# A change to a kernel

A Trainium2 kernel in Tile. Each change is traced through the code before it is run; then its result is given, and at the end why.

## The inputs

From the reference program:

~~~python
D_MODEL = 1024
BATCH = 1
SEQ = 1024
DEPTH = 1
MIX_WIDTH = D_MODEL
ATTN_WIDTH = MIX_WIDTH // 2
CONV_WIDTH = MIX_WIDTH - ATTN_WIDTH
HEAD_DIM = 64
N_HEADS = ATTN_WIDTH // HEAD_DIM
DILATED_PATTERNS = ((128, 1), (512, 4), (2048, 16))
CONV_KERNEL = 31
N_EXPERTS = 16
CAPACITY_FACTOR = 2
D_FF_EXPERT = 2816
ROPE_THETA = 10000.0
EPS = 1e-6
NEG_INF = -1e30
IN_COLS = 3 * ATTN_WIDTH + 2 * CONV_WIDTH
kernel_name = "hybrid_dilated_attn_conformer_ec_moe"
_drawn_inputs = setup_inputs
def setup_inputs(seed: int = 0) -> dict:
    key = jax.random.key(seed)
    ks = jax.random.split(key, 16)
    f32 = jnp.float32
    nrm = lambda k, shape, scale: jax.random.normal(k, shape, f32) * scale
    return {
        "x": jax.random.normal(ks[0], (BATCH, SEQ, D_MODEL), f32),
        "norm1_g": 1.0 + nrm(ks[1], (D_MODEL,), 0.02),
        "w_in": nrm(ks[2], (D_MODEL, IN_COLS), D_MODEL ** -0.5),
        "q_norm_g": 1.0 + nrm(ks[3], (HEAD_DIM,), 0.02),
        "k_norm_g": 1.0 + nrm(ks[4], (HEAD_DIM,), 0.02),
        "conv_dw_w": nrm(ks[5], (CONV_KERNEL, CONV_WIDTH), CONV_KERNEL ** -0.5),
        "conv_dw_b": nrm(ks[6], (CONV_WIDTH,), 0.01),
        "conv_ln_g": 1.0 + nrm(ks[7], (CONV_WIDTH,), 0.02),
        "conv_ln_b": nrm(ks[8], (CONV_WIDTH,), 0.01),
        "w_out": nrm(ks[9], (MIX_WIDTH, D_MODEL), MIX_WIDTH ** -0.5),
        "norm2_g": 1.0 + nrm(ks[10], (D_MODEL,), 0.02),
        "w_router": nrm(ks[11], (D_MODEL, N_EXPERTS), D_MODEL ** -0.5),
        "w1": nrm(ks[12], (N_EXPERTS, D_MODEL, D_FF_EXPERT), D_MODEL ** -0.5),
        "w3": nrm(ks[13], (N_EXPERTS, D_MODEL, D_FF_EXPERT), D_MODEL ** -0.5),
        "w2": nrm(ks[14], (N_EXPERTS, D_FF_EXPERT, D_MODEL), D_FF_EXPERT ** -0.5),
    }
def setup_inputs(seed=0):
    import zlib
    import numpy as np
    out = dict(_drawn_inputs(seed))
    spreads = {}
    factors = {'norm1_g': 4.393,
     'q_norm_g': 8.0,
     'k_norm_g': 8.0,
     'conv_dw_b': 5.033,
     'conv_ln_g': 4.456,
     'conv_ln_b': 8.0,
     'norm2_g': 3.995}
    for name, (base, spread) in spreads.items():
        noise = np.random.default_rng([zlib.crc32(name.encode()), seed]).standard_normal(out[name].shape)
        drawn = base * np.exp(spread * noise) if base else spread * noise
        out[name] = __import__('jax').numpy.asarray(drawn.astype(out[name].dtype))
    for name, factor in factors.items():
        out[name] = (out[name] * factor).astype(out[name].dtype)
    return out
~~~

## The kernel

This version passes the check below. Parts that the changes do not touch are left out, as marked.

~~~python
import itertools
import math
from collections import deque
from contextlib import ExitStack
from functools import partial
import numpy as np
import concourse.bass as bass
import concourse.tile as tile
from concourse import mybir
from concourse.masks import make_identity
F32 = mybir.dt.float32
F32R = mybir.dt.float32r
I32 = mybir.dt.int32
U32 = mybir.dt.uint32
BF16 = mybir.dt.bfloat16
AF = mybir.ActivationFunctionType
ALU = mybir.AluOpType
AX = mybir.AxisListType
P = 128
S = 1024
D = 1024
H = 8
HD = 64
NE = 16
CAP = 128
FF = 2816
EPS = 1e-6
NEG = -1.0e30
TAPS = 31
PADC = 15
VW = 130
NT = S // P
NTILE = 11
VTAPS = (13, 7)
GC = 0
DR = ([0, 1] * 6, 1, 5, 3, [0, 1] * 6)
LOADS = {1: 2, 4: 6}
FA, FQ, FV = (5, 6), ((7, 4, 1), (5, 4, 1)), (6, 6, 3, 0)
def build(ctx, tc, nc, I, out, dbg=None, stop=None):
    dbg = dbg or {}
    V, A, G, T = nc.vector, nc.scalar, nc.gpsimd, nc.tensor
    slots = ctx.enter_context(tc.tile_pool(name="slots", bufs=1))
    small = ctx.enter_context(tc.tile_pool(name="small", bufs=1))
    dram = ctx.enter_context(tc.tile_pool(name="dram", bufs=1, space=bass.MemoryType.DRAM))
    uid = [0]
    def nm(s):
        uid[0] += 1
        return f"{s}_{uid[0]}"
    def slot(i, shape, dt=F32, name="t"):
        return slots.tile([P] + list(shape), dt, tag=f"s{i}", name=nm(name))
    def wide(i, shape, dt=F32, name="b"):
        return slots.tile([P] + list(shape), dt, tag=f"b{i}", name=nm(name))
    def sm(shape, dt=F32, name="c", tag="", bufs=None):
        return small.tile(list(shape), dt, name=nm(name), tag=tag or nm(name), bufs=bufs)
    banks = {}
    def psS(name="S"):
        return banks["S"].tile([P, 2, 512], F32, tag="S", name=nm(name))
    def psA(name="A"):
        return banks["pool"].tile([P, 512], F32, tag="A", name=nm(name))
    def psB(name="B"):
        return banks["pool"].tile([P, 512], F32, tag="B", name=nm(name))
    def psC(name="C"):
        return banks["pool"].tile([P, 2, 512], F32, tag="C", name=nm(name))
    def psT(name="T"):
        return banks["pool"].tile([P, 512], F32, tag="T", name=nm(name))
    def psM(name="M"):
        return banks["pool"].tile([P, 512], F32, tag="M", name=nm(name))
    def psum_pool(name):
        return tc.tile_pool(name=name, bufs=2, space=bass.MemoryType.PSUM)
    def mm3(ps, xh, xl, wh, wl, start, stop_):
        T.matmul(ps, xh, wh, start=start, stop=False)
        T.matmul(ps, xh, wl, start=False, stop=False)
        T.matmul(ps, xl, wh, start=False, stop=stop_)
    def rsqrt(x, n, name):
        r = None
        for r in rsqrt_steps(x, n, name):
            pass
        return r
    def rsqrt_steps(x, n, name):
        r = sm([P, n], F32, name + "r", tag=name + "r", bufs=2)
        a = sm([P, n], F32, name + "a", tag=name + "a", bufs=2)
        V.tensor_scalar(a.bitcast(I32), x.bitcast(I32), 1, None, op0=ALU.logical_shift_right)
        yield r
        V.tensor_scalar(r.bitcast(I32), a.bitcast(I32), -1.0, float(0x5F3759DF), op0=ALU.mult, op1=ALU.add)
        for _ in range(3):
            yield r
            V.tensor_tensor(a, r, r, op=ALU.mult)
            yield r
            V.scalar_tensor_tensor(a, a, -0.5, x, op0=ALU.mult, op1=ALU.mult)
            yield r
            V.scalar_tensor_tensor(r, a, 1.5, r, op0=ALU.add, op1=ALU.mult)
        yield r
    ident = sm([P, P], F32, "ident")
    make_identity(nc, ident)
    g1 = sm([P, 8], F32, "g1")
    A.dma_start(g1, I["g1"])
    cw = sm([P, 4, TAPS + 3], F32, "cw")
    A.dma_start(cw, I["convc"])
    lnh = sm([P, 4, 2], F32, "lnh")
    V.tensor_scalar(lnh, cw[:, :, TAPS + 1:TAPS + 3], 0.5, None, op0=ALU.mult)
    gq = sm([P, 2, HD], F32, "gq", tag="stat")
    A.dma_start(gq, I["qkg"].partition_broadcast(P))
    def load_raw(src, s, name):
        r = slot(s, [2048], F32, name)
        nc.sync.dma_start(r, src)
        return r
    def split(raw, hi, lo):
        A.activation(hi, raw, AF.Copy)
        V.tensor_tensor(lo, raw, hi.bitcast(F32), op=ALU.subtract)
    g2t = sm([P, 8], F32, "g2t")
    A.dma_start(g2t, I["g2t"])
    wrr = sm([P, 8, NE], F32, "wrr")
    A.dma_start(wrr, I["w_router"])
    wr = sm([P, 8, 2, NE], F32R, "wr")
    def router_weights():
        V.tensor_tensor(wrr, wrr, g2t[:, :, None].to_broadcast([P, 8, NE]), op=ALU.mult)
        split(wrr, wr[:, :, 0], wr[:, :, 1])
    order = ExitStack()
    pools = ExitStack()
    banks["S"] = pools.enter_context(psum_pool("pss"))
    banks["pool"] = order.enter_context(psum_pool("psz"))
    x_v = I["x"].rearrange("(t p) d -> p t d", p=P)
    xT_v = I["xT"].rearrange("(j p) s -> p j s", p=P)
    raw_ab = {0: slot(8, [2048], F32, "rawab")}
    nc.sync.dma_start(raw_ab[0][:, 0:1024], I["w_ab"][0, :, 0:1024])
    xr = [slot(20 + i, [2, 1024], F32, "xr") for i in range(4)]
    xw = [wide(i, [2, 2, 1024], F32, "xs") for i in range(2)]
    xs = [xw[i // 2][:, i % 2] for i in range(4)]
    for half in range(2):
        c = slice(512 * half, 512 * half + 512)
        for j in range(0, 8, 2):
            nc.sync.dma_start(xr[j // 2][:, :, c], xT_v[:, j:j + 2, c])
        if half == 0:
            nc.sync.dma_start(raw_ab[0][:, 1024:2048], I["w_ab"][0, :, 1024:2048])
    raw_ab[1] = slot(9, [2048], F32, "rawab")
    for t in range(0, NT, 2):
        nc.sync.dma_start(xs[t // 2], x_v[:, t:t + 2])
        if t >= 4:
            c = slice(1024 * (t == 6), 1024 + 1024 * (t == 6))
            nc.sync.dma_start(raw_ab[1][:, c], I["w_ab"][1, :, c])
    def split_ab(i):
        raw = raw_ab[i] if i in raw_ab else load_raw(I["w_ab"][i], 8 + i % 2, "rawab")
        wh = slot(10 + 2 * (i % 2), [2, 8, P], F32R, "wabh")
        wl = slot(11 + 2 * (i % 2), [2, 8, P], F32R, "wabl")
        rv = raw.rearrange("p (a j c) -> p a j c", a=2, j=8)
        for a in range(2):
            split(rv[:, a], wh[:, a], wl[:, a])
        return wh, wl
    hT = [slot(j, [2, 1024], F32R, "hT") for j in range(8)]
    def split_h(half):
        c = slice(512 * half, 512 * half + 512)
        for j in range(8):
            src = xr[j // 2][:, j % 2, c]
            A.activation(hT[j][:, 0, c], src, AF.Copy, scale=g1[:, j:j + 1])
            V.scalar_tensor_tensor(hT[j][:, 1, c], src, g1[:, j:j + 1], hT[j][:, 0, c].bitcast(F32),
                                   op0=ALU.mult, op1=ALU.subtract)
    wab = {0: split_ab(0)}
    split_h(0)
    split_h(1)
    ss = sm([P, 8], F32, "ss")
    for t in range(NT):
        xt = xs[t // 2][:, t % 2]
        if t % 2:
            junk = sm([P, 1024], F32, "junk", tag="tmp4", bufs=1)
            A.activation(junk, xt, AF.Square, accum_out=ss[:, t:t + 1])
        else:
            junk = slot(13, [1024], F32, "junk")
            V.tensor_tensor_reduce(junk, xt, xt, scale=1.0, scalar=0.0, op0=ALU.mult, op1=ALU.add,
                                   accum_out=ss[:, t:t + 1])
    ms = sm([P, 8], F32, "ms")
    V.tensor_scalar(ms, ss, 1.0 / D, EPS, op0=ALU.mult, op1=ALU.add)
    rx = rsqrt(ms, 8, "rx")
    epsr = sm([P, 2, 8], F32, "epsr")
    V.tensor_scalar(epsr[:, 0], ms, HD * EPS, None, op0=ALU.mult)
    V.tensor_scalar(epsr[:, 1], ms, EPS, None, op0=ALU.mult)
    wab[1] = split_ab(1)
    rbc = slot(22, [1024], F32, "rbc")
    for half in range(2):
        pt = (psC("rb") if half == 0 else pt)
        for t in range(4):
            T.transpose(pt[:, half, t * P:(t + 1) * P], rx[:, 4 * half + t:4 * half + t + 1].to_broadcast([P, P]), ident)
        A.activation(rbc[:, 512 * half:512 * half + 512], pt[:, half], AF.Copy)
    UW = S + 2 * PADC
    u2 = [slot(18 + i, [2, UW], F32, "u") for i in range(2)]
    for i in range(4):
        G.memset(u2[i // 2][:, i % 2, 0:PADC], 0.0)
        G.memset(u2[i // 2][:, i % 2, PADC + S:], 0.0)
    acc2 = [slot(20 + i, [2, 1024], F32, "acc") for i in range(2)]
    def tap(E, out, acc, i, k):
        uv = u2[i // 2][:, i % 2, k:k + S]
        if acc is None:
            E.tensor_scalar(out, uv, cw[:, i, k:k + 1], cw[:, i, TAPS:TAPS + 1] if k == 0 else 0.0,
                            op0=ALU.mult, op1=ALU.add)
        else:
            E.scalar_tensor_tensor(out, uv, cw[:, i, k:k + 1], acc, op0=ALU.mult, op1=ALU.add)
    def taps(i, n, np_):
        ps = psC("cv").rearrange("p a b -> p (a b)")
        acc = acc2[i // 2][:, i % 2]
        for k in range(n):
            to = ps if k < np_ else acc
            tap(V, to, to if k else None, i, k)
            if k + 1 == np_:
                A.activation(acc, ps, AF.Copy)
            yield
    def taps_pool(i, k0, out, tmp):
        for k in range(k0, TAPS):
            if k == k0:
                tap(G, out, None, i, k)
            else:
                tap(G, tmp, None, i, k)
                G.tensor_tensor(out, out, tmp, op=ALU.add)
    conv = iter(())
    def fill(n):
        for _ in range(n):
            next(conv, None)
    def load_pieces(c):
        return [load_raw(I["w_qkv"][c, jh], 8 + jh, "rawqkv").rearrange("p (j c) -> p j c", j=4) for jh in range(2)]
    def piece_hi(raw, i):
        w = slot(10 + i, [2, 2, 512], F32R, "wqkv")
        A.activation(w[:, 0], raw[i // 2][:, 2 * (i % 2):2 * (i % 2) + 2], AF.Copy)
        return w
    def piece_lo(raw, i, w):
        V.tensor_tensor(w[:, 1], raw[i // 2][:, 2 * (i % 2):2 * (i % 2) + 2], w[:, 0].bitcast(F32), op=ALU.subtract)
    order2 = ExitStack()
    order2.enter_context(tc.manual_schedule(
        engines={mybir.EngineType.DVE, mybir.EngineType.PE, mybir.EngineType.Activation}))
    for i in range(4):
        wh, wl = wab[i]
        pab = [psC("pb") if i == 1 else psS("pb"), psS("pa")]
        for a, half in ((0, 0), (1, 0), (0, 1), (1, 1)) if i == 0 else ((0, 0), (0, 1), (1, 0), (1, 1)):
                c = slice(512 * half, 512 * half + 512)
                for j in range(8):
                    mm3(pab[a][:, half], wh[:, a, j], wl[:, a, j], hT[j][:, 0, c], hT[j][:, 1, c],
                        j == 0, j == 7)
        sg = sm([P, 2, 512], F32, "sg", tag="tmp4", bufs=1)
        uv = u2[i // 2][:, i % 2]
        if 0 < i < 3:
            wab[i + 1] = split_ab(i + 1)
        if i == 3:
            raw = load_pieces(0)
            w = []
            for k in range(2):
                w.append(piece_hi(raw, k))
                piece_lo(raw, k, w[k])
        fill(FA[0])
        for half in range(2):
            c = slice(512 * half, 512 * half + 512)
            V.tensor_tensor(sg[:, half], pab[0][:, half], rbc[:, c], op=ALU.mult)
            A.activation(sg[:, half], sg[:, half], AF.Sigmoid)
        fill(FA[1])
        for half in range(2):
            c = slice(512 * half, 512 * half + 512)
            V.tensor_tensor(sg[:, half], sg[:, half], rbc[:, c], op=ALU.mult)
        for half in range(2):
            V.tensor_tensor(uv[:, PADC + 512 * half:PADC + 512 * half + 512], pab[1][:, half], sg[:, half],
                            op=ALU.mult)
        if i < 3:
            conv = itertools.chain(conv, taps(i, *((TAPS, TAPS) if i < 2 else VTAPS)))
    vs = dram.tile([S + P, H * VW], F32, name="vs")
    zrow = slot(23, [H * VW], F32, "zrow")
    G.memset(zrow, 0.0)
    nc.sync.dma_start(vs[0:64, :], zrow[0:64])
    nc.sync.dma_start(vs[S + 64:S + 128, :], zrow[0:64])
    rope = slot(23, [4, NT, HD], F32, "rope")
    nc.sync.dma_start(rope[:, 0:2], I["rope"])
    for i in (1, 0):
        gb = gq[:, i, None, :].to_broadcast([P, NT, HD])
        G.tensor_tensor(rope[:, 2 * i], rope[:, 0], gb, op=ALU.mult)
        for h0, h1 in ((0, 32), (32, 0)):
            gs = gq[:, i, None, h1:h1 + 32].to_broadcast([P, NT, 32])
            G.tensor_tensor(rope[:, 2 * i + 1, :, h0:h0 + 32], rope[:, 1, :, h0:h0 + 32], gs, op=ALU.mult)
    qkb = [wide(i, [2, NT, 2, P], F32, "qkb") for i in range(2)]
    def z_pair(ps, tp, w):
        for j in range(8):
            wj = w[j // 2]
            for k in range(2):
                tok = slice((2 * tp + k) * P, (2 * tp + k + 1) * P)
                mm3(ps[:, k], hT[j][:, 0, tok], hT[j][:, 1, tok], wj[:, 0, j % 2], wj[:, 1, j % 2], j == 0, j == 7)
    for k in range(2, 4):
        w.append(piece_hi(raw, k))
        piece_lo(raw, k, w[k])
    def rotate(c, tp, yt, s2):
        yh = yt.rearrange("p k (h d) -> p (k h) d", d=HD)
        for k in range(2):
            t = 2 * tp + k
            V.tensor_scalar(s2[:, 8 * k:8 * k + 8], s2[:, 8 * k:8 * k + 8], 1.0 if c == 0 else 1.0 / HD,
                            epsr[:, c, t:t + 1], op0=ALU.mult, op1=ALU.add)
        yield
        r = None
        for r in rsqrt_steps(s2, 16, "rqk"):
            yield
        V.tensor_tensor(yh, yh, r[:, :, None].to_broadcast([P, 16, HD]), op=ALU.mult)
        yield
        y4 = yt.rearrange("p k (h d) -> p k h d", d=HD)
        t2 = sm([P, 2, H, HD], F32, "t2", tag="tmp4", bufs=1)
        tt = slice(2 * tp, 2 * tp + 2)
        for h0, h1 in ((0, 32), (32, 0)):
            V.tensor_tensor(t2[:, :, :, h0:h0 + 32], y4[:, :, :, h1:h1 + 32],
                            rope[:, 2 * c + 1, tt, None, h0:h0 + 32].to_broadcast([P, 2, H, 32]), op=ALU.mult)
        yield
        V.tensor_tensor(y4, y4, rope[:, 2 * c, tt, None, :].to_broadcast([P, 2, H, HD]), op=ALU.mult)
        yield
        for i in range(2):
            V.tensor_tensor(qkb[i][:, :, tt, c].rearrange("p a k d -> p k a d"),
                            yt.rearrange("p k (a d) -> p k a d", a=4)[:, :, 2 * i:2 * i + 2],
                            t2.rearrange("p k (a e) d -> p k a (e d)", a=4)[:, :, 2 * i:2 * i + 2], op=ALU.add)
    def mix(steps, others):
        others = list(others)
        n = 0
        for _ in steps:
            n += 1
            while others and others[0][0] <= n:
                others.pop(0)[1]()
        for _, f in others:
            f()
    yt2 = slot(22, [2, 2, 512], F32, "yt")
    before = None
    for c in range(2):
        raw = load_pieces(c + 1)
        for tp in range(4):
            ps = psS("pqk")
            z_pair(ps, tp, w)
            if tp == 3:
                w = [piece_hi(raw, k) for k in range(4)]
                piece_lo(raw, 0, w[0])
            yt = yt2[:, tp % 2]
            A.activation(yt, ps, AF.Copy)
            s2 = sm([P, 16], F32, "s2", tag="s2", bufs=2)
            yh = yt.rearrange("p k (h d) -> p (k h) d", d=HD)
            for kh in range(16):
                A.activation(sm([P, HD], F32, "sq", tag="sq", bufs=1), yh[:, kh], AF.Square,
                             accum_out=s2[:, kh:kh + 1])
            if tp == 3:
                others = [(n, partial(piece_lo, raw, k, w[k])) for k, n in ((1, 12), (2, 13), (3, 99))]
            else:
                others = [(3 * n, partial(fill, 1)) for n in range(FQ[c][tp])]
            mix(rotate(*before) if before is not None else (), others)
            before = c, tp, yt, s2
    QQ = slot(23, [2, 1024], F32R, "QQ")
    KK = [None, None]
    stg = [None, None]
    def stage(hp, which, halves, bank):
        if halves[0] == 0:
            stg[which] = slot(8 + which, [2, 1024], F32R, "stg")
        for i, half in enumerate(halves):
            for t in range(4):
                T.transpose(bank[i][:, t * P:(t + 1) * P], qkb[hp // 2][:, hp % 2, 4 * half + t, which], ident)
        for i, half in enumerate(halves):
            c = slice(512 * half, 512 * half + 512)
            A.activation(stg[which][:, 0, c], bank[i], AF.Copy)
            V.tensor_tensor(stg[which][:, 1, c], bank[i], stg[which][:, 0, c].bitcast(F32), op=ALU.subtract)
    def stage_half(hp, which, half):
        stage(hp, which, (half,), [psM("st")])
    def spread(k2, which):
        rows = slice(64 * k2, 64 * k2 + 64)
        for i in range(2):
            to = slice(64 * i, 64 * i + 64)
            if which == 0:
                nc.sync.dma_start(QQ[to, k2].bitcast(F32), stg[0][rows, i].bitcast(F32))
            else:
                nc.sync.dma_start(KK[k2][to].bitcast(F32), stg[1][rows].bitcast(F32))
    vst = slot(22, [2, H, VW], F32R, "vst")
    for c, b in ((HD, 1.0), (VW - 1, 0.0)):
        A.activation(vst[:, :, :, c], rope[:, 0, 0:2, 0:H], AF.Copy, scale=0.0, bias=b)
    for tp in range(4):
        ps = psS("pv")
        z_pair(ps, tp, w)
        if tp == 0:
            mix(rotate(*before), [(3 * n, partial(fill, 1)) for n in range(FV[tp])])
        for k in range(2):
            t = 2 * tp + k
            pv = ps[:, k].rearrange("p (h d) -> p h d", d=HD)
            A.activation(vst[:, k, :, 0:HD], pv, AF.Copy, scale=rx[:, t:t + 1])
        for k in range(2):
            t = 2 * tp + k
            pv = ps[:, k].rearrange("p (h d) -> p h d", d=HD)
            V.scalar_tensor_tensor(vst[:, k, :, HD + 1:VW - 1], pv, rx[:, t:t + 1], vst[:, k, :, 0:HD].bitcast(F32),
                                   op0=ALU.mult, op1=ALU.subtract)
            nc.sync.dma_start(vs[64 + t * P:64 + (t + 1) * P, :],
                              vst[:, k].bitcast(F32).rearrange("p h d -> p (h d)"))
        if tp < 2 and stop != "z":
            bank = psC("st")
            stage(0, tp, (0, 1), [bank[:, 0], bank[:, 1]])
            if tp == 0:
                spread(0, 0)
                spread(1, 0)
        if tp > 0:
            fill(FV[tp])
    spare = u2[0][:, 0, 0:S]
    taps_pool(3, 0, acc2[1][:, 1], spare)
    taps_pool(2, VTAPS[0], spare, sm([P, S], F32, "tap", tag="tmp4", bufs=1))
    def conv_sum():
        assert next(conv, None) is None
        G.tensor_tensor(acc2[1][:, 0], acc2[1][:, 0], spare, op=ALU.add)
    if stop == "z":
        fill(TAPS * 3)
        conv_sum()
    order.close()
    banks["pool"] = pools.enter_context(psum_pool("psx"))
    if "qk" in dbg:
        for c in range(2):
            for a in range(4):
                nc.sync.dma_start(dbg["qk"][:, c, :, a * P:(a + 1) * P], qkb[a // 2][:, a % 2, :, c])
    if "acc" in dbg:
        for i in range(2):
            nc.sync.dma_start(dbg["acc"][:, 2 * i:2 * i + 2], acc2[i])
    if stop == "z":
        order2.close()
        pools.close()
        return
    OW = HD + 2
    KK = [slot(1 + i, [2, 1024], F32R, "KK") for i in range(2)]
    VA = slot(3, [2, 8, VW], F32R, "VA")
    VL = sm([P, 2, VW], F32R, "VL", tag="VL")
    mo = slot(4, [3 * 256 + 2 * NT * OW], F32, "mo")
    masks = mo[:, 0:3 * 256].rearrange("p (a k) -> p a k", a=3)
    nc.sync.dma_start(masks, I["masks"])
    VB = slot(5, [2, 8, VW], F32R, "VB")
    SP = [slot(6 + i, [2, 4, 256], F32, "SP") for i in range(2)]
    PT = [slot(10 + i, [2, 4, 2, P], F32R, "pT") for i in range(2)]
    O = slot(12, [2, NT, 2, HD], F32, "O")
    OB = mo[:, 3 * 256:].rearrange("p (k t c) -> p k t c", k=2, c=OW)
    OBn = slot(13, [2, 2, NT, OW], F32, "ob")
    stat = sm([P, NT, 2, H], F32, "stat", tag="stat")
    obs = dram.tile([S, H * OW], F32, name="obs")
    obs_v = obs.rearrange("(b p r) c -> p r b c", b=2, r=4)
    obs_n = obs.rearrange("(t p) c -> p t c", p=P)
    vs_a = vs.rearrange("(c p) w -> p c w", p=P)
    vs_b = vs[64:64 + S].rearrange("(b p r) w -> p r b w", b=2, r=4)
    small_ops = deque()
    def drip(k=1, late=True):
        while k and small_ops and (late or small_ops[0][1] != "late"):
            small_ops[0][1] = next(small_ops[0][0], "end")
            if small_ops[0][1] == "end":
                small_ops.popleft()
            else:
                k -= 1
    def drain():
        while small_ops:
            drip()
    units = [(h, grp, q4) for h in range(H) for grp in (1, 0) for q4 in range(2)]
    NU = len(units)
    V.memset(SP[0][:, 1, 0, 0:64], 0.0)
    V.memset(SP[1][:, 1, 3, 192:256], 0.0)
    def load_v(h):
        k2 = h % 2
        for r in range(4):
            nc.sync.dma_start(VB[:, k2, 2 * r:2 * r + 2].bitcast(F32), vs_b[:, r, :, h * VW:(h + 1) * VW])
        nc.sync.dma_start(VA[:, k2].bitcast(F32), vs_a[:, 0:8, h * VW:(h + 1) * VW])
        nc.sync.dma_start(VL[:, k2].bitcast(F32), vs_a[:, 8, h * VW:(h + 1) * VW])
    def keys(b):
        lo, hi = max(0, b * P - 64), min(S, b * P + 192)
        off = lo - (b * P - 64)
        return lo, hi, slice(off, off + hi - lo)
    def scores(n):
        h, grp, q4 = units[n]
        k2 = h % 2
        Qh, Kh, Kl = QQ[:, k2], KK[k2][:, 0], KK[k2][:, 1]
        ps = psS("sc").rearrange("p a (b k) -> p (a b) k", b=2)
        for i in range(4):
            b = 4 * q4 + i
# ... lines 462 to 465 left out
            else:
# ... lines 467 to 469 left out
                kl = Kl.rearrange("p (t r) -> p r t", r=4)[:, r]
                c = slice(0, 256)
            T.matmul(ps[:, i, c], q, kh, start=True, stop=False)
            T.matmul(ps[:, i, c], q, kl, start=False, stop=True)
        return ps
    def highest(n):
        h, grp, q4 = units[n]
        t = slice(4 * q4, 4 * q4 + 4)
        return stat[:, t, 1, h] if grp == 0 else OB[:, h % 2, t, HD + 1]
    def maxima(n, ps):
        h, grp, q4 = units[n]
        s, st = SP[n % 2][:, (n // 2) % 2], highest(n)
        for i in range(4):
            b = 4 * q4 + i
            c, mk = (keys(b)[2], masks[:, 0]) if grp == 0 else (slice(0, 256), masks[:, 1 + b % 2])
            V.tensor_tensor_reduce(s[:, i, c], ps[:, i, c], mk[:, c], scale=1.0, scalar=-3.0e38, op0=ALU.add,
                                   op1=ALU.max, accum_out=st[:, i:i + 1])
            drip(1, False)
        ng = sm([P, 4], F32, "ng", tag="ng", bufs=4)
        V.tensor_scalar(ng, st, -1.0, None, op0=ALU.mult)
        return ng
    def exponentials(n, ng):
        h, grp, q4 = units[n]
        s = SP[n % 2][:, (n // 2) % 2]
        for i in range(4):
            c = keys(4 * q4 + i)[2] if grp == 0 else slice(0, 256)
            A.activation(s[:, i, c], s[:, i, c], AF.Exp, bias=ng[:, i:i + 1])
    def turned(n):
        s, pt = SP[n % 2][:, (n // 2) % 2], PT[n % 2]
        tp = [psT("pp") for _ in range(2)]
        ph = [pt[:, 0, 2 * ii:2 * ii + 2].rearrange("p i c q -> p (i c q)") for ii in range(2)]
        for ii in range(2):
            for i in range(2):
                for c in range(2):
                    T.transpose(tp[ii][:, (2 * i + c) * P:(2 * i + c + 1) * P],
                                s[:, 2 * ii + i, c * P:(c + 1) * P], ident)
            A.activation(ph[ii], tp[ii], AF.Copy)
            V.tensor_tensor(pt[:, 1, 2 * ii:2 * ii + 2].rearrange("p i c q -> p (i c q)"), tp[ii],
                            ph[ii].bitcast(F32), op=ALU.subtract)
# ... lines 509 to 511 left out
        k2, pt = h % 2, PT[n % 2]
# ... lines 513 to 533 left out
    def wide4(po):
        x = po[:, 0:HD + 1]
        return bass.AP(x.tensor, x.offset, [x.ap[0], (VW, 4), (1, HD + 1)])
    def gathered(n, po):
        h, grp, q4 = units[n]
        t = slice(4 * q4, 4 * q4 + 4)
        if grp == 0:
            dst = O[:, (h // 2) % 2, t, h % 2]
            A.activation(dst, wide4(po)[:, :, 0:HD], AF.Copy)
            V.tensor_copy(stat[:, t, 0, h], wide4(po)[:, :, HD])
        else:
            dst = OB[:, h % 2, t, 0:HD + 1]
            A.activation(dst, wide4(po), AF.Copy)
        lo = po[:, 0:3 * VW].rearrange("p (i d) -> p i d", i=3)[:, :, HD + 1:VW - 1]
        V.tensor_tensor(dst[:, 0:3, 0:HD], lo, dst[:, 0:3, 0:HD], op=ALU.add)
        if grp == 1 and q4 == 1:
            hw = slice(h * OW, (h + 1) * OW)
            for r in range(4):
                nc.sync.dma_start(obs_v[:, r, :, hw], OB[:, h % 2, 2 * r:2 * r + 2])
            nc.sync.dma_start(OBn[:, (h // 2) % 2, h % 2], obs_n[:, :, hw])
    attnT = [None, None]
    def mixT(c, half):
        if c >= 4:
            x = convT[2 * half + c % 4 // 2][:, c % 2]
        else:
            if attnT[half] is None:
                attnT[half] = wide(half, [4, 2, 512], F32R, "attnT")
            x = attnT[half][:, c]
        return x[:, 0], x[:, 1]
    def join(hp, E):
        a_ = sm([P, 4, 2, NT], F32, "jn", tag="jn", bufs=2)
        A_ = stat[:, :, :, 2 * hp:2 * hp + 2].rearrange("p t a h -> p a h t")
        B_ = OBn[:, hp % 2, :, :, HD:OW].rearrange("p h t a -> p a h t")
        V.tensor_tensor(a_[:, 0], A_[:, 1], B_[:, 1], op=ALU.max)
        yield
        V.tensor_tensor(a_[:, 1], A_[:, 1], a_[:, 0], op=ALU.subtract)
        yield
        V.tensor_tensor(a_[:, 2], B_[:, 1], a_[:, 0], op=ALU.subtract)
        yield "late"
        A.activation(a_[:, 1:3], a_[:, 1:3], AF.Exp)
        yield
        V.tensor_tensor(a_[:, 0], a_[:, 1], A_[:, 0], op=ALU.mult)
        yield
        V.tensor_tensor(a_[:, 3], a_[:, 2], B_[:, 0], op=ALU.mult)
        yield
        V.tensor_tensor(a_[:, 0], a_[:, 0], a_[:, 3], op=ALU.add)
        yield
        V.reciprocal(a_[:, 3], a_[:, 0])
        yield
        V.tensor_tensor(a_[:, 1], a_[:, 1], a_[:, 3], op=ALU.mult)
        yield
        V.tensor_tensor(a_[:, 2], a_[:, 2], a_[:, 3], op=ALU.mult)
        yield
        o = O[:, hp % 2].rearrange("p t h d -> p h t d")
        bn = OBn[:, hp % 2, :, :, 0:HD]
        E.tensor_tensor(o, o, a_[:, 1, :, :, None].to_broadcast([P, 2, NT, HD]), op=ALU.mult)
        E.tensor_tensor(bn, bn, a_[:, 2, :, :, None].to_broadcast([P, 2, NT, HD]), op=ALU.mult)
        E.tensor_tensor(o, o, bn, op=ALU.add)
    def attn_turned(hp, half):
        pt = psM("aT")
        for t in range(4):
            T.transpose(pt[:, t * P:(t + 1) * P], O[:, hp % 2, 4 * half + t].rearrange("p h d -> p (h d)"), ident)
        xh, xl = mixT(hp, half)
        A.activation(xh, pt, AF.Copy)
        V.tensor_tensor(xl, pt, xh.bitcast(F32), op=ALU.subtract)
    xn = [slot(18 + i, [4, 512], F32, "xn") for i in range(2)]
    bst, mv = sm([P, NT, 6], F32, "bst"), sm([P, NT, 2], F32, "mv")
    def conv_tokens(t):
        pt, x_ = psM("cn"), xn[t // 4][:, t % 4]
        for i in range(4):
            T.transpose(pt[:, i * P:(i + 1) * P], acc2[i // 2][:, i % 2, t * P:(t + 1) * P], ident)
        A.activation(x_, pt, AF.Copy)
        V.bn_stats(bst[:, t], x_)
        V.bn_aggr(mv[:, t], bst[:, t])
    def conv_norm(half):
        ve = sm([P, 4], F32, "ve", tag="ve", bufs=2)
        V.tensor_scalar(ve, mv[:, 4 * half:4 * half + 4, 1], 1.0, EPS, op0=ALU.mult, op1=ALU.add)
        yield
        r = None
        for r in rsqrt_steps(ve, 4, "rl"):
            yield
        nb = sm([P, 4], F32, "nb", tag="nb", bufs=2)
        V.tensor_tensor(nb, mv[:, 4 * half:4 * half + 4, 0], r, op=ALU.mult)
        yield
        V.tensor_scalar(nb, nb, -1.0, None, op0=ALU.mult)
        for t in range(4):
# ... lines 620 to 623 left out
    def conv_turned(i, half):
# ... lines 625 to 629 left out
        pt = psM("cb")
        for t in range(4):
            T.transpose(pt[:, t * P:(t + 1) * P], xn[half][:, t, i * P:(i + 1) * P], ident)
        th, cv = cvs[0][:, 0], cvs[0][:, 1]
        A.activation(th, pt, AF.Tanh, scale=lnh[:, i, 0:1], bias=lnh[:, i, 1:2])
        A.activation(cv, pt, AF.Identity, scale=lnh[:, i, 0:1], bias=lnh[:, i, 1:2])
        V.scalar_tensor_tensor(cv, th, 1.0, cv, op0=ALU.add, op1=ALU.mult)
    def conv_split(i, half):
        xh, xl = mixT(4 + i, half)
        A.activation(xh, cvs[0][:, 1], AF.Copy)
        V.tensor_tensor(xl, cvs[0][:, 1], xh.bitcast(F32), op=ALU.subtract)
    wo = {}
    def load_wo(u_, s_raw):
        wo[u_] = [load_raw(I["w_out"][u_], s_raw, "rawwo").rearrange("p (j c) -> p j c", j=2)]
    def split_wo(u_, jj, s_hi, s_lo, E):
        if jj == 0:
            wo[u_] = [slot(s_hi, [2, 1024], F32R, "woh"), slot(s_lo, [2, 1024], F32R, "wol")] + wo[u_]
        hi, lo, raw = wo[u_]
        A.activation(hi[:, jj], raw[:, jj], AF.Copy)
        E.tensor_tensor(lo[:, jj], raw[:, jj], hi[:, jj].bitcast(F32), op=ALU.subtract)
    extra = {}
    def later(f, *args):
        small_ops.append([f(*args), None])
    def at(n, f, *args):
        extra.setdefault(n, []).append((f, args))
    for hp in range(3):
        for i in range(4):
            at(max(8 * hp - 2 + i, i // 2), stage_half, hp + 1, i // 2, i % 2)
        at(8 * hp + 9, later, join, hp, G)
        for half in range(2):
# ... lines 660 to 706 left out
        for half in range(2):
            attn_turned(3, half)
        for i, half in ((2, 0), (3, 0), (0, 1), (1, 1), (2, 1), (3, 1)):
# ... lines 710 to 722 left out
    HW = D + NE
# ... lines 724 to 733 left out
    h2s = dram.tile([S, HW], F32, name="h2s")
# ... lines 735 to 738 left out
    def largest(i):
        c = top[:, 2 * P * i:2 * P * (i + 1)]
        for k in range(CAP // 8):
            m8 = best[i][:, 8 * k:8 * k + 8]
            V.max(m8, c)
            yield
            if k + 1 < CAP // 8:
                V.match_replace(c, m8, c, -1.0)
                yield
    def join_best(a, b):
        x, y = both
        V.tensor_tensor(x, a, b[:, ::-1], op=ALU.max)
        yield
        for k in range(7):
            d = CAP >> (k + 1)
            to = a if k == 6 else y
            v, w = (z.rearrange("p (n h d) -> p n h d", h=2, d=d) for z in (x, to))
            V.tensor_tensor(w[:, :, 0], v[:, :, 0], v[:, :, 1], op=ALU.max)
            yield
            V.tensor_tensor(w[:, :, 1], v[:, :, 0], v[:, :, 1], op=ALU.min)
            yield
            x, y = to, x
    out_v = out.rearrange("(t p) d -> p t d", p=P)
# ... lines 762 to 766 left out
    ORDER = (0, 1, 4, 5, 2, 6, 7, 3)
    class Token:
        def __init__(self, t):
            self.t, self.xt, self.h2, self.h2T = t, xt2[:, t % 2], h22[:, t % 2], h2T2[t % 2]
            nc.sync.dma_start(self.xt, x_v[:, t])
            self.ps = [psA("wo"), psB("wo")]
        def product(self, k0, k1):
            half_t, tt = self.t // 4, self.t % 4
            tok = slice(tt * P, (tt + 1) * P)
            for k in range(k0, k1):
                half, i, a = k // 24, k % 24 // 3, k % 3
                c = ORDER[i]
                wh, wl = wo[c // 2][:2]
                xh, xl = mixT(c, half_t)
                n_ = slice(512 * half, 512 * half + 512)
                w_ = wl[:, c % 2, n_] if a == 1 else wh[:, c % 2, n_]
                T.matmul(self.ps[half], (xl if a == 2 else xh)[:, tok], w_, start=i == 0 and a == 0,
                         stop=i == 7 and a == 2)
        def residual(self, half):
            n_ = slice(512 * half, 512 * half + 512)
            V.tensor_tensor(self.xt[:, n_], self.ps[half], self.xt[:, n_], op=ALU.add)
            if half:
                nc.sync.dma_start(out_v[:, self.t], self.xt)
        def squares(self):
            A.activation(self.h2[:, 0:D], self.xt, AF.Square, accum_out=ss2[:, self.t:self.t + 1])
        def turned(self, q):
            pt = psT("hT2")
            for j in range(4):
                T.transpose(pt[:, j * P:(j + 1) * P], self.xt[:, (4 * q + j) * P:(4 * q + j + 1) * P], ident)
            hh, hl = (self.h2T[:, i, 4 * q:4 * q + 4].rearrange("p j t -> p (j t)") for i in range(2))
            A.activation(hh, pt, AF.Copy)
            if self.t == NT - 1:
                V.tensor_tensor(hl, pt, hh.bitcast(F32), op=ALU.subtract)
            else:
                A.activation(xf, pt, AF.Copy)
                G.tensor_tensor(hl, xf, hh.bitcast(F32), op=ALU.subtract)
        def norm(self):
            ms2 = sm([P, 1], F32, "ms2", tag="ms2", bufs=2)
            V.tensor_scalar(ms2, ss2[:, self.t:self.t + 1], 1.0 / D, EPS, op0=ALU.mult, op1=ALU.add)
            for n, self.r in enumerate(rsqrt_steps(ms2, 1, "rh")):
                drip(DR[0][n] if self.t < NT - 1 else DR[4][n])
        def scaled(self):
            A.activation(self.h2[:, 0:D], self.xt, AF.Copy, scale=self.r)
            G.tensor_tensor(self.h2[:, 0:D], self.h2[:, 0:D], g2, op=ALU.mult)
        def router(self):
            pr = psM("pr")
            for j in range(8):
                w_ = wr[:, j].rearrange("p a e -> p (a e)")
                T.matmul(pr[0:2 * NE, 0:P], w_, self.h2T[:, 0, j], start=(j == 0), stop=False)
                T.matmul(pr[0:2 * NE, 0:P], w_, self.h2T[:, 1, j], start=False, stop=(j == 7))
            self.lT = sm([2 * NE, P], F32, "lT", tag="lT", bufs=2)
            A.activation(self.lT, pr[0:2 * NE, 0:P], AF.Copy)
        def softmax(self):
            pl = psM("pl")
            T.transpose(pl[:, 0:2 * NE], self.lT, ident[0:2 * NE, 0:2 * NE])
            lg = sm([P, NE], F32, "lg", tag="lg", bufs=2)
            sc = sm([P, 4], F32, "rsc", tag="rsc", bufs=2)
# ... lines 824 to 832 left out
            V.reciprocal(sc[:, 3:4], sc[:, 2:3])
            V.tensor_scalar(self.afr, af[:, :, None].to_broadcast([P, NE, NT]), sc[:, 3:4], None, op0=ALU.mult)
            G.tensor_copy(afall[:, :, self.t], self.afr[:, :, 0])
            self.scaled()
            G.tensor_copy(self.h2[:, D:HW], self.afr[:, :, 0])
            nc.sync.dma_start(h2s[self.t * P:(self.t + 1) * P, :], self.h2)
        def spread(self):
            pa = psM("pa")
            T.transpose(pa[:, 0:P], self.afr.rearrange("p e g -> p (e g)"), ident)
            A.activation(top[:, self.t * P:(self.t + 1) * P], pa[:, 0:P], AF.Copy)
    XT = (0, 11)
    HL = [(9, 22), (1, 18), (23, 2)]
    RAW = ["b1", 20, 21, "b2", "b3", 6, 7, 3, 10, 19, 5, "b0", 4]
    FIRST = [19, 5, "b0", "b1", 20, 21, "b2", "b3", 6, 7, 11, 3, 10, 19, 5, "b0", 4]
    nexp = NE if stop is None else 0 if stop == "route" else int(stop[1:])
    stream = []
    for e in range(nexp):
        for c in range(7):
# ... lines 851 to 854 left out
            if p_ is None and e:
                stream.append(("w2", e - 1, 10))
            elif p_ is not None and p_ < 5:
                stream += [("w2", e, 2 * p_), ("w2", e, 2 * p_ + 1)]
    if nexp:
        stream.append(("w2", nexp - 1, 10))
    raws, parts, wides = {}, {}, {}
    def load_to(n):
        for i in range(len(raws), min(n, len(stream))):
            nme, e, k = stream[i]
            s_ = FIRST[i] if i < len(FIRST) else RAW[(i - len(FIRST)) % len(RAW)]
            if isinstance(s_, str):
                a, b = int(s_[1:]) // 2, int(s_[1:]) % 2
                if i < len(FIRST) and not b and a not in wides:
                    wides[a] = wide(a, [2, 2048], F32, "raww")
                raws[i] = wides[a][:, b]
                nc.sync.dma_start(raws[i], I[nme][e, k])
            else:
                raws[i] = load_raw(I[nme][e, k], s_, "rw")
    def split_weight(i, E):
        a, b = HL[i % len(HL)]
        wh = slot(a, [2048], F32R, "wh")
        wl = slot(b, [2048], F32R, "wl")
        for hf in range(2):
            c = slice(1024 * hf, 1024 * hf + 1024)
            A.activation(wh[:, c], raws[i][:, c], AF.Copy)
            E.tensor_tensor(wl[:, c], raws[i][:, c], wh[:, c].bitcast(F32), op=ALU.subtract)
        parts[i] = wh, wl
    used = [0]
    def weight(key):
        i = used[0]
        used[0] += 1
        assert stream[i] == key
        load_to(i + 1)
        if i not in parts:
            split_weight(i, V)
        return parts.pop(i)
# ... lines 892 to 952 left out
    G.tensor_copy(before_b, before_t)
    G.tensor_tensor(to_b, same_e[:, None, :].to_broadcast([P, NT, P]), is_t[:, :, None].to_broadcast([P, NT, P]),
                    op=ALU.mult)
    pw = psM("pw")
    T.transpose(pw[:, 0:P], afall.rearrange("p e t -> p (e t)"), ident)
    A.activation(W, pw[:, 0:P], AF.Copy)
    load_to(len(FIRST) - 4)
    for i in range(min(3, len(stream))):
# ... lines 961 to 963 left out
    for _ in largest(3):
        next(joins, None)
    for _ in joins:
        pass
    order2.close()
    pools.close()
# ... lines 970 to 993 left out
    V.tensor_tensor(pos, run[:, 0], gt, op=ALU.mult)
    rows = psC("rows").rearrange("p a b -> p (a b)")
    for t in range(NT):
        T.matmul(rows[:, t * P:(t + 1) * P], to_b[:, t], pos, start=True, stop=True)
# ... lines 998 to 1002 left out
    fm = sm([P, NT, 16], F32, "fm")
    V.tensor_tensor(fm, ff[:, None, :].to_broadcast([P, NT, 16]), is_t[:, :, None].to_broadcast([P, NT, 16]),
                    op=ALU.mult)
    pg = psM("pg")
# ... lines 1007 to 1020 left out
    def gather(e):
        xe = xy[:, 0:HW]
        G.indirect_dma_start(out=xe, out_offset=None, in_=h2s[:, :],
                             in_offset=bass.IndirectOffsetOnAxis(ap=idx[:, e:e + 1], axis=0))
        return xe
    def transposed(e, xe):
        xT = slot(XT[e % 2], [2, 8, P], F32R, "xTe")
        for q in range(2):
            pt = psT("xeT")
            for j in range(4):
                T.transpose(pt[:, j * P:(j + 1) * P], xe[:, (4 * q + j) * P:(4 * q + j + 1) * P], ident)
            hh = xT[:, 0, 4 * q:4 * q + 4].rearrange("p j t -> p (j t)")
            A.activation(hh, pt, AF.Copy)
            V.tensor_tensor(xT[:, 1, 4 * q:4 * q + 4].rearrange("p j t -> p (j t)"), pt, hh.bitcast(F32),
                            op=ALU.subtract)
        G.tensor_copy(gate[:, e:e + 1], xe[:, D + e:D + e + 1])
        return xT
    def width(c):
        return 512 if c < 5 else 256
    def up(ps, nme, e, c, xT):
        w = width(c)
        for jh in range(2 if c < 5 else 1):
            wh, wl = weight((nme, e, 2 * c + jh))
            nj = 2048 // w
            for jj in range(nj):
                j = nj * jh + jj
                n_ = slice(jj * w, (jj + 1) * w)
                mm3(ps[:, 0:w], xT[:, 0, j], xT[:, 1, j], wh[:, n_], wl[:, n_], j == 0, j == 7)
    def h_turned(h, c):
        w = width(c)
        pt = psT("hT")
        for k in range(w // P):
            T.transpose(pt[:, k * P:(k + 1) * P], h[:, k * P:(k + 1) * P], ident)
        hT_ = hts[:, (c % 2)]
        hh = hT_[:, 0, 0:w // P].rearrange("p j t -> p (j t)")
        A.activation(hh, pt[:, 0:w], AF.Copy)
        V.tensor_tensor(hT_[:, 1, 0:w // P].rearrange("p j t -> p (j t)"), pt[:, 0:w], hh.bitcast(F32),
                        op=ALU.subtract)
        return hT_
    def down(py, hT_, e, c):
        for kk in range(0, width(c) // P, 2):
            u_ = 2 * c + kk // 2
            wh, wl = weight(("w2", e, u_))
            for k in range(2):
                f = 2 * u_ + k
                for half in range(2):
                    n_ = slice(k * 1024 + half * 512, k * 1024 + half * 512 + 512)
                    mm3(py[half], hT_[:, 0, kk + k], hT_[:, 1, kk + k], wh[:, n_], wl[:, n_],
                        f == 0, f == FF // P - 1)
    def store(py, e):
        ys = xy[:, HW:HW + D]
        for half in range(2):
            V.tensor_scalar(ys[:, 512 * half:512 * half + 512], py[half], gate[:, e:e + 1], None, op0=ALU.mult)
        G.indirect_dma_start(out=out[:, :], out_offset=bass.IndirectOffsetOnAxis(ap=idx[:, e:e + 1], axis=0),
                             in_=ys, in_offset=None, compute_op=ALU.add)
# ... lines 1076 to 1078 left out
    for e in range(nexp):
        py = [psM("y"), psM("y")]
        for c in range(6):
            w = width(c)
            pa, pb = psA("w1"), psB("w3")
            up(pa, "w1", e, c, xT)
            if pend is not None:
                hT_ = h_turned(*pend[:2])
            sg = sg2[:, c % 2]
            A.activation(sg[:, 0:w], pa[:, 0:w], AF.Silu)
            up(pb, "w3", e, c, xT)
            V.tensor_tensor(sg[:, 0:w], pb[:, 0:w], sg[:, 0:w], op=ALU.mult)
            if pend is not None:
                _, pc, ppy, pe = pend
# ... lines 1093 to 1102 left out
    sg, c, py, e = pend
# ... lines 1104 to 1106 left out
def layouts(inputs):
    f = {k: np.asarray(v) for k, v in inputs.items()}
    c = np.ascontiguousarray
    L = {}
# ... lines 1111 to 1139 left out
    same = (e[:, None] == e[None, :])
# ... lines 1141 to 1153 left out
def kernel(**inputs):
# ... lines 1155 to 1157 left out
    L = layouts(inputs)
    aps, arrays = {}, {}
    for k, a in L.items():
        arrays[f"in_{k}"] = a
        aps[k] = nc.dram_tensor(f"in_{k}", a.shape, mybir.dt.from_np(a.dtype), kind="ExternalInput").ap()
    out = nc.dram_tensor("out_0_dram", (1, S, D), F32, kind="ExternalOutput").ap()
# ... lines 1164 to 1169 left out
~~~

## The check

Each version is built for the chip and then run in the instruction-level simulator with its race detector on. The run must end, and the outputs must be finite and agree with the reference within bounds. A version can fail by a data race, a semaphore race, a deadlock, NaN or inf, wrong values, a read of memory that it has not written, or a refusal by the build. The simulator fills memory that was never written with NaN and refuses most reads of bytes that still belong to an earlier tile. Tile gives a tile its slot at its first write; tiles of one tag take their slots in the order in which the code first writes them, while other ready work may be reordered; a deadlock over slots is found when the kernel is built.

## Change 1, to the kernel above

~~~diff
--- before.py
+++ after.py
@@ -143,9 +143,10 @@
         wh = slot(10 + 2 * (i % 2), [2, 8, P], F32R, "wabh")
         wl = slot(11 + 2 * (i % 2), [2, 8, P], F32R, "wabl")
         rv = raw.rearrange("p (a j c) -> p a j c", a=2, j=8)
+        wab[i] = wh, wl
         for a in range(2):
             split(rv[:, a], wh[:, a], wl[:, a])
-        return wh, wl
+            yield
     hT = [slot(j, [2, 1024], F32R, "hT") for j in range(8)]
     def split_h(half):
         c = slice(512 * half, 512 * half + 512)
@@ -154,17 +155,22 @@
             A.activation(hT[j][:, 0, c], src, AF.Copy, scale=g1[:, j:j + 1])
             V.scalar_tensor_tensor(hT[j][:, 1, c], src, g1[:, j:j + 1], hT[j][:, 0, c].bitcast(F32),
                                    op0=ALU.mult, op1=ALU.subtract)
-    wab = {0: split_ab(0)}
+    wab = {}
+    for _ in split_ab(0):
+        pass
     split_h(0)
     split_h(1)
     ss = sm([P, 8], F32, "ss")
+    early = split_ab(1)
     for t in range(NT):
+        if t == 6:
+            next(early)
         xt = xs[t // 2][:, t % 2]
         if t % 2:
             junk = sm([P, 1024], F32, "junk", tag="tmp4", bufs=1)
             A.activation(junk, xt, AF.Square, accum_out=ss[:, t:t + 1])
         else:
-            junk = slot(13, [1024], F32, "junk")
+            junk = slot(19, [1024], F32, "junk")
             V.tensor_tensor_reduce(junk, xt, xt, scale=1.0, scalar=0.0, op0=ALU.mult, op1=ALU.add,
                                    accum_out=ss[:, t:t + 1])
     ms = sm([P, 8], F32, "ms")
@@ -173,13 +179,15 @@
     epsr = sm([P, 2, 8], F32, "epsr")
     V.tensor_scalar(epsr[:, 0], ms, HD * EPS, None, op0=ALU.mult)
     V.tensor_scalar(epsr[:, 1], ms, EPS, None, op0=ALU.mult)
-    wab[1] = split_ab(1)
+    for _ in early:
+        pass
     rbc = slot(22, [1024], F32, "rbc")
-    for half in range(2):
-        pt = (psC("rb") if half == 0 else pt)
-        for t in range(4):
-            T.transpose(pt[:, half, t * P:(t + 1) * P], rx[:, 4 * half + t:4 * half + t + 1].to_broadcast([P, P]), ident)
-        A.activation(rbc[:, 512 * half:512 * half + 512], pt[:, half], AF.Copy)
+    def norms_out():
+        for half in range(2):
+            for t in range(4):
+                T.transpose(rb[:, half, t * P:(t + 1) * P], rx[:, 4 * half + t:4 * half + t + 1].to_broadcast([P, P]),
+                            ident)
+            A.activation(rbc[:, 512 * half:512 * half + 512], rb[:, half], AF.Copy)
     UW = S + 2 * PADC
     u2 = [slot(18 + i, [2, UW], F32, "u") for i in range(2)]
     for i in range(4):
@@ -224,18 +232,33 @@
     order2 = ExitStack()
     order2.enter_context(tc.manual_schedule(
         engines={mybir.EngineType.DVE, mybir.EngineType.PE, mybir.EngineType.Activation}))
+    def z_ab(i, pab, parts_):
+        wh, wl = wab[i]
+        for a, half in parts_:
+            c = slice(512 * half, 512 * half + 512)
+            for j in range(8):
+                mm3(pab[a][:, half], wh[:, a, j], wl[:, a, j], hT[j][:, 0, c], hT[j][:, 1, c], j == 0, j == 7)
+    pab_next = [psS("pb"), psS("pa")]
+    rb = psC("rb")
     for i in range(4):
-        wh, wl = wab[i]
-        pab = [psC("pb") if i == 1 else psS("pb"), psS("pa")]
-        for a, half in ((0, 0), (1, 0), (0, 1), (1, 1)) if i == 0 else ((0, 0), (0, 1), (1, 0), (1, 1)):
-                c = slice(512 * half, 512 * half + 512)
-                for j in range(8):
-                    mm3(pab[a][:, half], wh[:, a, j], wl[:, a, j], hT[j][:, 0, c], hT[j][:, 1, c],
-                        j == 0, j == 7)
+        pab = pab_next
+        if i == 0:
+            z_ab(0, pab, ((0, 0), (1, 0), (0, 1), (1, 1)))
+            pab_next = [psC("pb")]
+            z_ab(1, pab_next, ((0, 0),))
+            norms_out()
+        else:
+            if i == 1:
+                pab.append(psS("pa"))
+                z_ab(1, pab, ((0, 1), (1, 0), (1, 1)))
+            else:
+                pab = [psS("pb"), psS("pa")]
+                z_ab(i, pab, ((0, 0), (0, 1), (1, 0), (1, 1)))
         sg = sm([P, 2, 512], F32, "sg", tag="tmp4", bufs=1)
         uv = u2[i // 2][:, i % 2]
         if 0 < i < 3:
-            wab[i + 1] = split_ab(i + 1)
+            for _ in split_ab(i + 1):
+                pass
         if i == 3:
             raw = load_pieces(0)
             w = []
~~~

### Trace

1. The diff, in order.
 - `split_ab` becomes a generator. It records `wab[i] = wh, wl` before the splits and yields after each `a`. Slots 10 to 13.
 - `wab = {}`, and `split_ab(0)` is run to its end.
 - `early = split_ab(1)`, with `next(early)` at t == 6 of the squares loop.
 - The even-t `junk` moves from tag s13 to tag s19.
 - `for _ in early` finishes the second half. The rx transposes move into `norms_out`.
 - New `z_ab`, `pab_next` and `rb = psC("rb")`. For i = 0 the code does all of product 0, a quarter of product 1, then `norms_out`; i = 1 does the remaining three quarters. PSUM tags S and C.
 - `split_ab(i + 1)` is run through a loop.

2. Generator. Does every caller consume it? `split_ab(0)` is looped to the end. `split_ab(1)` gets one `next`, which creates the tiles, sets `wab[1]`, splits a = 0 and yields. `for _ in early: pass` then splits a = 1 and exhausts it. For i = 1 and 2, `for _ in split_ab(i + 1): pass` runs 2 and 3. The name `wab` is bound by `wab = {}` before the first call. All four entries exist before `wh, wl = wab[i]` reads them.

3. Data for the early half. At t == 6 the split reads `rv[:, 0]`, columns 0 to 1023 of `raw_ab[1]`. The load loop covers them at t = 4 with `c = slice(0, 1024)`, and columns 1024 to 2047 at t = 6. Both DMAs are issued in code before the split, so the read-after-write edge exists. The last-half split reads the second range after the loop. Nothing unwritten is read.

4. Slots 12 and 13. `wh` of product 1 goes to s12 and `wl` to s13. With the old `junk` in s13, a split at t = 6 would have preceded the last junk tile of that tag (t = 6 itself) while `wl` was live. The diff moves `junk` to `slot(19, [1024], ...)`, so s13 holds only `wl` here. Later, `wab[3]` takes s12 and s13 after product 1's last matmul, whose quarters precede the loop's i = 2 split in PE order.

5. Slot 19. Who else has it now? `u2[1] = slot(19, [2, UW])` is first written by `G.memset(u2[i // 2]...)` for i = 2, after all eight squares. The junk tiles at t = 0, 2, 4, 6 come first, each written by one `tensor_tensor_reduce` and never read. `xr` uses 20 to 23, so it does not overlap. The memset waits for the release of the t = 6 junk, and DVE does not depend on that memset for its squares. No cycle. A 4 KiB tile is under the 8,432 bytes of `u2`, so the tag does not grow.

6. rbc, slot 22. Its first write moves into `norms_out`. The tag's order is `xr[2]`, `rbc`, then `yt2`. `xr[2]` is last read by `split_h`, earlier in code. `rbc` is last read at i = 3's `sg` multiply, before the `yt` copy. Its first read is i = 0's `V.tensor_tensor(sg[:, half], pab[0][:, half], rbc[:, c], ...)`, which follows `norms_out()` in the same trip. Both halves, 0 to 511 and 512 to 1023, are written by then.

7. Product arithmetic, i = 0 and 1. `z_ab(0, ...)` does four (a, half) groups of 24 matmuls. `z_ab(1, pab_next, ((0, 0),))` fills `pb` half 0; then `pab = pab_next`, `pab.append(psS("pa"))` and ((0, 1), (1, 0), (1, 1)) complete it. All four quarters are done once. Each half is its own 2 KiB bank, so the start flag of (0, 1) does not clear (0, 0)'s bits: the Trainium skill, "PSUM — Partial Sum Buffer", limits the clear to the bank that holds the output. For i = 2 and 3 a fresh pair of S tiles and all four quarters follow. `pab[0]` is pb and `pab[1]` pa throughout, as the gating lines expect.

8. S slots, two of them. Trip 0 takes both. Trip 1's `pa` needs trip 0's `pb` or `pa` free. That release needs DVE's reads, which need `rbc`, which needs ACT's copy of `rb`, which needs PE's transposes. In PE order the transposes come before the (0, 1), (1, 0) quarters. In DVE order the trip-0 gating precedes trip 1's work. So PE is never waiting on something behind itself.

9. C slots, two of them. Does `rb` after `pb` make a cycle? `pb` is written first, `rb` second. At i = 1 `fill(FA[0])` runs five taps whose `ps = psC("cv")` is written by DVE before DVE reads `pb` of trip 1. If the third tile had to take `pb`'s slot, DVE would wait for its own later instruction. Slots are taken from a free pool, not in rotation: `rb` is freed by its second ACT copy, which depends on PE transposes and `rx` and on nothing behind the `cv` write in DVE order, so `cv` gets that slot. In trip 0 `fill` finds an empty `conv`, so no earlier claimant exists. Later `cv` tiles come after `pb` is released. This was the suspicion with most weight; it closes on the release by `A.activation(rbc[...], rb[:, half], AF.Copy)`.

10. Transposes in `norms_out`. PE takes `rx`, computed by DVE before the manual block with no PE input, and `ident`. PE writes half 1 while ACT copies half 0: two banks, so the bank collision named by "PSUM — Partial Sum Buffer" in the Trainium skill does not arise, and ACT's wait on each half is tracked.

11. Remaining splits. `split_ab(2)` loads s8 and writes s10, s11 after product 0's reads, which stand earlier on PE. The ACT and DVE copies there precede the fills in the same order as before the change. New operands are the old instructions with the same memories and types. The left-out lines do not decide any of this.

12. Weighing. Steps 2 to 11 give no unwritten read, no unordered pair and no slot cycle, provided slots come from the free pool. The riskiest new access is DVE's first `cv` write at i = 1, closed by the release of `rb` after its ACT copies. The forecast is that the check is met.

Verdict before the run: it passes the check (chance of passing: 85 in 100).

### Result

The version passed the check.

## Why change 1 passed

A near version deadlocked:

~~~text
DeadlockException: Deadlock detected!
Tile junk_44_174 (needed by I-175, InstCustomDveAnt from kernel.py::174) is waiting for a slot of tag 's13' of pool 'slots' (bufs=1); all of that tag's slots are held by wabl_43_171.
Tile rawqkv_77_683 (needed by I-684, InstDMACopy from kernel.py::105) is waiting for a slot of tag 's8' of pool 'slots' (bufs=1); all of that tag's slots are held by rawab_64_430.
Tile rawqkv_78_685 (needed by I-686, InstDMACopy from kernel.py::105) is waiting for a slot of tag 's9' of pool 'slots' (bufs=1); all of that tag's slots are held by rawab_71_557.
[cut]
~~~

From that version to this one:

~~~diff
--- before.py
+++ after.py
@@ -171,5 +171,5 @@
             A.activation(junk, xt, AF.Square, accum_out=ss[:, t:t + 1])
         else:
-            junk = slot(13, [1024], F32, "junk")
+            junk = slot(19, [1024], F32, "junk")
             V.tensor_tensor_reduce(junk, xt, xt, scale=1.0, scalar=0.0, op0=ALU.mult, op1=ALU.add,
                                    accum_out=ss[:, t:t + 1])
~~~

The weakest place is tag `s13`. `next(early)` at t == 6 puts product 1's `wl` in `slot(11 + 2 * (i % 2), ...)`, which is slot 13, before the t = 6 square writes its junk. In the passing code that junk is `slot(19, [1024], F32, "junk")`, so it never queues behind `wl`. `s19` is next needed by `u2[1]`, whose first memset follows the squares.

The near version differs only in that line, with `slot(13, ...)`. Its message names `junk_44_174`, needed by I-175, waiting for `s13`, held by `wabl_43_171`. That pair is printed; the rest of the ring is likely, read from the code. `wabl` is free only after product 1's last reads. In PE order the `norms_out` transposes come before its remaining quarters. They read `rx`, which comes from `ms` and so from `ss`, and the t = 6 square must write `ss` together with the blocked junk.

The `rawqkv` waits on `s8` and `s9` are likely consequences: their holders are later `rawab` loads.

The deciding rule comes from the account of Tile under The check and from the message: a tile takes its slot at its first write and, with `bufs=1`, waits until the holder is released. Before the change, `split_ab(1)` stood after the squares loop, so all junk came first.

On a chip. No chip run of this version is shown, and a pass in the simulator leaves that open.

The trace in hindsight. The forecast was right, and step 4 decided it: it saw that the t = 6 junk in s13 would come after the live `wl`. It stopped there and did not follow the ring through `ss`, `rx` and the transposes that makes it a deadlock.

Step 4 also says product 1's quarters "precede the loop's i = 2 split in PE order". That split runs on `A.activation` and `V.tensor_tensor`, not on PE; the order holds in the code.

Step 12 ranks the first `cv` write as riskiest, resting on slots coming from a free pool. The pass shows no slot cycle at `cv` in this version; a rotating order was not run. No step rested on left-out lines.

To carry over. When a tile's first write is moved ahead of another tile of the same `bufs=1` tag, check whether the earlier holder's last reader needs, through any chain, a result of the waiting instruction.
